# A change to a kernel

A Trainium2 kernel in raw Bass. Each change is traced through the code before it is run; then its result is given, and at the end why.

## The inputs

From the reference program:

~~~python
D_MODEL = 1024
BATCH = 1
SEQ = 256
DEPTH = 2
N_HEADS_MLA = 8
MLA_QK_NOPE = 64
MLA_QK_ROPE = 32
MLA_V = 64
MLA_Q_RANK = 768
MLA_KV_RANK = 256
MLA_QK = MLA_QK_NOPE + MLA_QK_ROPE
N_HEADS_SB = 8
SB_HEAD = 64
N_HEADS_MOBA = 8
MOBA_HEAD = 64
MOBA_BLOCK = 256
MOBA_TOPK = 3
MOBA_Q_CHUNK = 32
Q_BLOCK = 128
ROPE_THETA = 500000.0
PARTIAL_ROPE_DIM = MOBA_HEAD // 4
D_FF = 4 * D_MODEL
N_BRANCH = 3
EPS = 1e-6
NEG_INF = -1e30
W_MLA = N_HEADS_MLA * MLA_V
W_SB = N_HEADS_SB * SB_HEAD
W_MOBA = N_HEADS_MOBA * MOBA_HEAD
IN_SPLITS = (MLA_Q_RANK, MLA_KV_RANK, MLA_QK_ROPE, 3 * W_SB, 3 * W_MOBA, N_BRANCH * D_MODEL)
D_IN = sum(IN_SPLITS)
SPLIT_POINTS = [int(v) for v in np.cumsum(IN_SPLITS)[:-1]]
GRID_W = 64
CTX_LEN = 256
D_MIX = D_MODEL
W_F = D_MIX // 4
W_ATT = D_MIX // 4
W_CONV = D_MIX // 4
W_POOL = D_MIX // 4
HEAD_DIM = 64
N_HEADS = W_ATT // HEAD_DIM
N_KV_HEADS = N_HEADS // 2
GQA = N_HEADS // N_KV_HEADS
KV_DIM = N_KV_HEADS * HEAD_DIM
F_HEADS = 4
def setup_inputs(seed=0):
    out = dict(first_inputs(seed))
    for name, value in second_inputs(seed + 1).items():
        if name != "x":
            out[name + "_2"] = value
    return out
def setup_inputs(seed=0):
    import zlib
    import numpy as np
    out = dict(_drawn_inputs(seed))
    spreads = {}
    factors = {'norm1_g': 4.847,
     'q_norm_g': 8.0,
     'kv_norm_g': 8.0,
     'final_norm_g': 2.745,
     'ctx_2': 6.793,
     'b_mod_2': 2.819,
     'q_gain_2': 28.794,
     'k_gain_2': 29.594,
     'conv_b_2': 43.37,
     'pool_scale_2': 4.818}
    for name, (base, spread) in spreads.items():
        noise = np.random.default_rng([zlib.crc32(name.encode()), seed]).standard_normal(out[name].shape)
        drawn = base * np.exp(spread * noise) if base else spread * noise
        out[name] = __import__('jax').numpy.asarray(drawn.astype(out[name].dtype))
    for name, factor in factors.items():
        out[name] = (out[name] * factor).astype(out[name].dtype)
    return out
~~~

## The kernel

This version passes the check below. Parts that the changes do not touch are left out, as marked.

~~~python
from contextlib import ExitStack
from functools import partial
import numpy as np
import concourse.bass as bass
from concourse import mybir
F32 = mybir.dt.float32
F32R = mybir.dt.float32r
BF16 = mybir.dt.bfloat16
I32 = mybir.dt.int32
ACT = mybir.ActivationFunctionType
ALU = mybir.AluOpType
AX_X = mybir.AxisListType.X
# ... lines 13 to 18 left out
DEPTH = 2
HD = 64
# ... lines 21 to 25 left out
RAW = 5
CHUNK_RING = 3
SPLIT = 2
SLOT = KT * CW
# ... lines 30 to 39 left out
GB, WSB, GC, WMB, GA, WMLA, WOUT, FF = 22, 26, 28, 32, 34, 38, 40, 44
FF_ORDER = [("up", 0), ("up", 1), ("down", 0), ("up", 2), ("down", 1), ("up", 3), ("down", 2), ("down", 3)]
FF_STEPS = [(kind, q, c) for kind, q in FF_ORDER for c in range(4)]
N_CHUNKS = FF + len(FF_STEPS)
PAIR_STEP = [6, 8, 10, 12, 17, 19, 21, 23, 25, 27, 29, 31]
PAIR_LAG = 2
# ... lines 46 to 77 stand in the diff
SPREAD_STEP = 16
R_ADA, R_N1, R_N2, R_QN, R_KVN, R_MOD2 = 0, 48, 56, 64, 70, 72
N_ROWS = R_MOD2 + N_MOD2
GROUP_COLS = 16
def is_down(j):
    return j >= FF and FF_STEPS[j - FF][0] == "down"
# ... lines 84 to 91 left out
RING = [sum(units_of(i % N_CHUNKS) for i in range(g)) for g in range(DEPTH * N_CHUNKS + 1)]
DONE = [sum(max(1, units_of(i % N_CHUNKS)) for i in range(g)) for g in range(DEPTH * N_CHUNKS + 1)]
UP_NO = {FF + i: 4 * q + c for i, (kind, q, c) in enumerate(FF_STEPS) if kind == "up"}
DOWN_END = {q: FF + i + 1 for i, (kind, q, c) in enumerate(FF_STEPS) if kind == "down" and c == 3}
NORM1, NORM_Q, NORM_KV, NORM2 = range(4)
K_IDENT, K_ONES, K_TRI, K_BLK, K_PAST, K_NEG = (i * P for i in range(6))
# ... lines 98 to 129 left out
class Links:
    def __init__(self, engine, sem):
        self.engine, self.sem, self.n = engine, sem, 0
    def __call__(self, instruction):
        self.n += 1
        instruction.then_inc(self.sem, 1)
        self.engine.wait_ge(self.sem, self.n)
def row_products(pe, out, c, tiles, first, last):
    for j, (t, moving) in enumerate(tiles):
        product = pe.matmul(out[32 * j:32 * j + 32, :], c[:, t, :], moving, start=first, stop=last,
                            skip_group_check=True)
    return product
# ... lines 142 to 146 left out
class Memory:
# ... lines 148 to 153 left out
    def sem(self, name):
        s = self.stack.enter_context(self.nc.semaphore(f"{self.tag}_{name}"))
        self.sems.append(s)
        return s
# ... lines 158 to 167 left out
def first_layers(nc, a, keep):
    with ExitStack() as stack:
        m = Memory(nc, stack, "first")
        raw = [m.sb(f"raw{i}", [P, SLOT]) for i in range(RAW)]
# ... lines 172 to 212 left out
        start_ada = [raw[3][:], raw[4][:], raw[5], gate.rearrange("p k t -> p (k t)"), area[:, 12 * S:20 * S], raw[2][:],
                     raw[1][:], raw[3][:]]
        c_rows = area[0:3 * KT, 0:P]
        rows = [area[0:N_ROWS, (1 + l) * P:(2 + l) * P] for l in range(DEPTH)]
# ... lines 217 to 232 left out
        cols_ps = t_bank[0][:, 256:256 + DEPTH * N_ROWS]
        acc = [s_bank[0], s_bank[1], t_bank[0], o_bank]
        rows_ps = misc
        group_ps = misc[:, 0:GROUP_COLS]
        ssq = {n: (t_bank[1] if n in (NORM1, NORM2) else misc)[:, 0:S] for n in (NORM1, NORM_Q, NORM_KV, NORM2)}
        const_in, c_in, pos_in, rows_in = (m.sem(n) for n in ("const_in", "c_in", "pos_in", "rows_in"))
        x_in = m.sem("x_in")
        start_in = [m.sem(f"start_in{i}") for i in range(len(START_UNITS))]
        raw_in = [m.sem(f"raw_in{i}") for i in range(RAW + 1)]
        evacuated = [m.sem(f"evacuated{i}") for i in range(2)]
        x_turned, c_turned, c_expd, c_cleared, c_ready, cols_turned, cols_ready = (
            m.sem(n) for n in ("x_turned", "c_turned", "c_expd", "c_cleared", "c_ready", "cols_turned", "cols_ready"))
        pos_ready, pos_spread, ang_ready, sin_ready, table_ready = (
# ... lines 246 to 253 stand in the diff
        ident, ones = k[:, K_IDENT:K_IDENT + P], k[:, K_ONES:K_ONES + P]
        tri, past = k[:, K_TRI:K_TRI + P], k[:, K_PAST:K_PAST + P]
        eps_col = k[:, K_COL + COL_EPS:K_COL + COL_EPS + 1]
        one_col = k[:, K_ONES:K_ONES + 1]
        def diagonal(t):
# ... lines 259 to 279 stand in the diff
                return KT, QK
            if UQ <= j < UKV:
                return Q_RANK // P, 2 * QK
            if j == UKV:
                return KV_RANK // P, 1024
# ... lines 285 to 287 left out
        def source_of(j):
# ... lines 289 to 305 left out
            if j < FF:
                return "w_out", 0, (j - WOUT) * CW
            kind, q, c = FF_STEPS[j - FF]
            return ("w_ff1", 0, q * D + c * CW) if kind == "up" else ("w_ff2", q * D, c * CW)
# ... lines 310 to 312 left out
        def half_columns(g, half):
            nk, nc_ = shape_of(g % N_CHUNKS)
            n = nk // 2 * nc_
            return slice(half * n, half * n + n)
        def split_ahead(split, g, half):
            if g + SPLIT < DEPTH * N_CHUNKS:
                early = half_columns(g + SPLIT, 0).stop <= half_columns(g, 0).stop and units_of(g % N_CHUNKS) <= 2
# ... lines 320 to 322 left out
                    split(g + SPLIT, half)
        def landed(engine, item):
            buffer, n = place[item]
            engine.wait_ge(raw_in[buffer], 16 * (n + 1))
        def norms_before(j):
# ... lines 328 to 333 stand in the diff
            engine.wait_ge(evacuated[u % 2], u // 2 + 1)
        def pair_stage(j):
            return [(n, s) for s in (2, 1, 0) for n, at in enumerate(PAIR_STEP) if at + s * PAIR_LAG == j]
        def qkv(branch):
            return {SB: (sb_q, sb_k, sb_v), MB: (mb_q, mb_k, mb_v), MLA: (mla_q, mla_k, mla_v)}[branch]
# ... lines 339 to 344 left out
        rope_no = {j: n for n, j in enumerate(sorted(ropes))}
        def table(kind, which, lo, hi, n):
            t = {("mla", 0): keep.cos_mla, ("mla", 1): keep.sin_mla, ("mb", 0): keep.cos_mb,
                 ("mb", 1): keep.sin_mb}[kind, which]
            return t[lo:hi, :].rearrange("p (a t) -> p a t", a=1).broadcast_to([hi - lo, n, S])
        def split_high(act, g, half):
            landed(act, ("chunk", g))
# ... lines 352 to 356 left out
            c = half_columns(g, half)
            act.activation(w_hi[g % SPLIT][:, c], raw[g % CHUNK_RING][:, c], ACT.Copy).then_inc(hi_made, 1)
        def split_low(dve, g, half):
            dve.wait_ge(hi_made, 2 * g + half + 1)
            c = half_columns(g, half)
# ... lines 362 to 368 stand in the diff
        def group_columns(pe, n):
            pe.wait_ge(rows_copied, n + 1)
            sel = K_SEL + 4 if GROUPS[n][1] == "mod2" else K_SEL
            select_columns(pe, group_ps, row_sums, k[:, sel:sel + 4]).then_inc(columns_done, 1)
        def keep_group(dve, n):
            l, kind, g = GROUPS[n]
            dve.wait_ge(columns_done, n + 1)
            if kind == "mod2":
                picked = group_ps.rearrange("p (b h v) -> p h b v", b=4, h=2)
                kept = keep.mod2[:, l, 8 * g:8 * g + 8, :].rearrange("p (h b) v -> p h b v", h=2)
                bias = all_cols[:, l, R_MOD2 + 8 * g:R_MOD2 + 8 * g + 8].rearrange("p (h b) -> p h b", h=2)
                for v in range(2):
                    last = dve.tensor_tensor(kept[:, :, :, v], picked[:, :, :, v], bias, ALU.add)
            else:
                at = GROUP_COLS * g
# ... lines 384 to 389 stand in the diff
            link(dve.scalar_tensor_tensor(out=var[:], in0=var[:], scalar=-0.5, in1=rstd[:], op0=ALU.mult, op1=ALU.mult))
            link(dve.tensor_tensor(var[:], var[:], rstd[:], ALU.mult))
            link(dve.scalar_tensor_tensor(out=rstd[:], in0=var[:], scalar=1.5, in1=rstd[:], op0=ALU.add, op1=ALU.mult))
        def layer(l, next_x_ready):
            base = l * N_CHUNKS
            cols, mod = all_cols[:, l, :], all_mod[:, l, :]
            sq_ready, ssq_done, rstd_guess, ssq_used, full_ready, h_hi_made, h_ready = (
                m.sem(f"{n}{l}") for n in ("sq_ready", "ssq_done", "rstd_guess", "ssq_used", "full_ready", "h_hi_made", "h_ready"))
            lat_scaled, lat_hi_made, lat_ready = (m.sem(f"{n}{l}") for n in ("lat_scaled", "lat_hi_made", "lat_ready"))
            rope_swapped, rope_cos, rope_done, kpe_spread = (
                m.sem(f"{n}{l}") for n in ("rope_swapped", "rope_cos", "rope_done", "kpe_spread"))
            scores_done, second_done = (m.sem(f"{n}{l}") for n in ("scores_done", "second_done"))
            z_ready, max_ready, exp_ready, prob_ready = (
                m.sem(f"{n}{l}") for n in ("z_ready", "max_ready", "exp_ready", "prob_ready"))
            arg_ready, arg_exp, prob_t_ready, o_hi_made, o_ready = (
                m.sem(f"{n}{l}") for n in ("arg_ready", "arg_exp", "prob_t_ready", "o_hi_made", "o_ready"))
            gate_ready, merge_added, merged_hi, merged_ready = (
                m.sem(f"{n}{l}") for n in ("gate_ready", "merge_added", "merged_hi", "merged_ready"))
            ff_hi_made, ff_ready, x_ready = (m.sem(f"{n}{l}") for n in ("ff_hi_made", "ff_ready", "x_ready"))
            def tensor(pe):
                def products(j, outs, nk, first=None, frees=True, start=True, stop=True):
                    for t in range(nk):
                        if 2 * t in (0, nk):
                            pe.wait_ge(lo_made, 2 * (base + j) + 1 + (t > 0))
                        if first is not None:
                            pe.wait_ge(*first(t))
                        for n, (out, still, moving) in enumerate(outs):
                            pe.matmul(out, still[0](t), moving[0](t), start=start and t == n == 0, stop=False,
                                      skip_group_check=True)
                            pe.matmul(out, still[0](t), moving[1](t), start=False, stop=False,
                                      skip_group_check=True)
                            last = pe.matmul(out, still[1](t), moving[0](t), start=False,
                                             stop=stop and t == nk - 1, skip_group_check=True)
# ... lines 423 to 443 stand in the diff
                            pe.wait_ge(sq_ready, 4 * (norm == NORM2) + t // 2 + 1)
                        last = pe.matmul(ssq[norm], ones, sq[:, t, :], start=t == 0, stop=t == KT - 1)
                    last.then_inc(ssq_done, 1)
                def latent_squares(norm):
                    lo, hi = (0, 6) if norm == NORM_Q else (6, 8)
                    for t in range(lo, hi, 2):
                        wait_evacuated(pe, RING[base + QL + t // 2])
                    pe.wait_ge(ssq_used, norm)
                    pe.wait_ge(group_kept, groups_before(base + LAT_STEP[norm - NORM_Q]))
                    for t in range(lo, hi):
                        last = pe.matmul(ssq[norm], ones, sq[:, t, :], start=t == lo, stop=t == hi - 1)
                    last.then_inc(ssq_done, 1)
                def scores(n):
                    branch, pair = n // 4, n % 4
                    q, kk, _ = qkv(branch)
                    if pair == 0:
                        for j in {SB: range(QL), MB: range(MBV, UQ), MLA: ()}[branch]:
                            wait_evacuated(pe, RING[base + j])
                        if branch == MB:
                            pe.wait_ge(rope_done, rope_no[MBV - 1] + 1)
                        if branch == MLA:
                            for e in range(6):
                                wait_evacuated(pe, RING[base + UKV] + e)
# ... lines 467 to 532 left out
                def chunk(j):
# ... lines 534 to 559 left out
                    elif is_out(j):
# ... lines 561 to 565 left out
                    elif is_down(j):
                        _, q, c = FF_STEPS[j - FF]
# ... lines 568 to 570 left out
                    else:
                        first = None
                        if j in (0, FF):
                            first = lambda t: (h_ready, 8 * (j == FF) + t + 1)
# ... lines 575 to 579 left out
                for j in range(N_CHUNKS):
                    if j == FF:
                        sum_squares(NORM2)
                    for n, stage in pair_stage(j):
                        (scores, second_products, values)[stage](n)
                    if j == LAT_STEP[0]:
                        latent_squares(NORM_Q)
                    if j == LAT_STEP[1]:
# ... lines 588 to 597 stand in the diff
                    for t in range(0, KT, 2):
                        if norm == NORM2:
                            wait_evacuated(act, RING[base + WOUT + t // 2])
                        else:
                            act.wait_ge(x_ready, t // 2 + 1)
# ... lines 603 to 647 left out
                def evacuate(j):
                    if is_out(j) or WOUT <= j < FF or is_down(j):
                        return
                    for e in range(units_of(j)):
                        u = RING[base + j] + e
                        act.wait_ge(unit_done, DONE[base + j] + e + 1)
                        done, bank = evacuated[u % 2], dense[u % 2]
                        two = bank[:].rearrange("p (m t) -> p m t", m=2)
                        if j < SBV:
                            dst = (sb_q if j < SBK else sb_k)[:, 2 * (j % 2):2 * (j % 2) + 2, :]
                            act.activation(dst, two, ACT.Copy,
                                           scale=HEAD_SCALE if j < SBK else 1.0).then_inc(done, 1)
                        elif j in (SBV, SBV + 1, MBV, MBV + 1):
                            v, c = (sb_v, j - SBV) if j < QL else (mb_v, j - MBV)
                            act.activation(v[:, :, c * CW:(c + 1) * CW], two, ACT.Copy).then_inc(done, 1)
                        elif j == KPE:
                            act.activation(kpe[64:96, :], bank[64:96, 0:S], ACT.Copy).then_inc(done, 1)
                        elif j < KPE:
                            t = 2 * (j - QL)
                            act.activation(lat[:, t:t + 2, :], two, ACT.Copy)
                            act.activation(sq[:, t:t + 2, :], two, ACT.Square).then_inc(done, 1)
                        elif j < MBV:
                            act.activation(ropes[j][0], two, ACT.Copy,
                                           scale=HEAD_SCALE if j < MBK else 1.0).then_inc(done, 1)
                        elif j < UKV:
                            act.activation(mla_q[0:QK, 2 * (j - UQ):2 * (j - UQ) + 2, :], two[0:QK], ACT.Copy,
                                           scale=MLA_SCALE).then_inc(done, 1)
                        elif j == UKV and e < 4:
                            act.activation(mla_k[0:HD, 2 * e:2 * e + 2, :], two[0:HD], ACT.Copy).then_inc(done, 1)
                        elif j == UKV:
                            if e == 4:
                                act.wait_ge(kpe_spread, 1)
                            act.activation(mla_v[:, e - 4, :], bank[:], ACT.Copy).then_inc(done, 1)
                        elif j < WOUT:
                            t = 2 * ((j - GB) % 6)
                            if t == 0 and j > GB:
                                wait_evacuated(act, RING[base + j] - 1)
                            g = gate[:, t:t + 2, :]
                            act.activation(g, two, ACT.Exp, scale=-1.0).then_inc(done, 1)
# ... lines 687 to 689 left out
                        else:
                            n, (_, q, c) = UP_NO[j], FF_STEPS[j - FF]
                            act.activation(relu[n % 2], two, ACT.Relu).then_inc(done, 1)
# ... lines 693 to 696 left out
                            if c == 0 and q >= 2:
                                act.wait_ge(unit_done, DONE[base + DOWN_END[q - 2]])
# ... lines 699 to 727 left out
            def gpsimd(pool):
                for j in range(N_CHUNKS):
                    if j in ropes:
                        t, lo, hi, kind, _ = ropes[j]
                        n = t.shape[1]
                        pool.wait_ge(rope_swapped, rope_no[j] + 1)
                        pool.tensor_tensor(t, t, table(kind, 0, lo, hi, n), ALU.mult).then_inc(rope_cos, 1)
# ... lines 735 to 741 left out
                    if WMB <= j < GA or WMLA <= j < WOUT:
                        for e in range(2):
                            t = 4 * (j % 2) + 2 * e
                            wait_evacuated(pool, RING[base + j] + e)
                            pool.tensor_tensor(merged[:, t:t + 2, :], merged[:, t:t + 2, :], gated[:, t:t + 2, :],
                                               ALU.add).then_inc(merge_added, 1)
            def vector(dve, link):
# ... lines 749 to 753 left out
                def norm_x(n, norm):
                    if l or n:
                        rstd_end(norm, D)
                    dve.wait_ge(group_kept, GROUPS.index((l, "ada", 2 * n)) + 1)
# ... lines 758 to 787 left out
                def rope(j):
                    t, lo, hi, kind, swap = ropes[j]
                    n, no = t.shape[1], rope_no[j]
                    wait_evacuated(dve, RING[base + j])
# ... lines 792 to 796 left out
                    dve.tensor_tensor(t, t, other, ALU.add).then_inc(rope_done, 1)
# ... lines 798 to 834 left out
                def evacuate(j):
                    if j in ropes:
                        rope(j)
                    elif is_out(j):
                        first = {WSB: 0, WMB: 1, WMLA: 2}[j - j % 2]
                        dve.wait_ge(gate_ready, 4 * first + 4)
                        for e in range(2):
                            t, u = 4 * (j % 2) + 2 * e, RING[base + j] + e
                            dve.wait_ge(unit_done, DONE[base + j] + e + 1)
# ... lines 844 to 849 left out
                    elif WOUT <= j < FF:
                        u = RING[base + j]
                        dve.wait_ge(unit_done, DONE[base + j] + 1)
# ... lines 853 to 859 left out
                    elif is_down(j) and FF_STEPS[j - FF][1] == 3:
                        c = FF_STEPS[j - FF][2]
                        dve.wait_ge(unit_done, DONE[base + j + 1])
                        last = residual(2 * c, acc[c], 40)
                        if l + 1 < DEPTH:
                            last.then_inc(next_x_ready, 1)
                def residual(t, bank, gate_at):
                    for c in range(2):
                        last = dve.scalar_tensor_tensor(
                            out=keep.x[:, t + c, :], in0=bank[:, c * S:(c + 1) * S],
                            scalar=mod[:, gate_at + t + c:gate_at + t + c + 1], in1=keep.x[:, t + c, :],
                            op0=ALU.mult, op1=ALU.add)
# ... lines 872 to 876 left out
                for j in range(N_CHUNKS):
                    if j == FF:
# ... lines 879 to 881 left out
                    for n in groups_at(base + j, SELECT_LAG):
                        keep_group(dve, n)
                    if j == WOUT:
                        dve.wait_ge(group_kept, GROUPS.index((l, "ada", 1)) + 1)
                    split_ahead(partial(split_low, dve), base + j, 0)
                    evacuate(j)
                    split_ahead(partial(split_low, dve), base + j, 1)
                    for i, at in enumerate(LAT_STEP):
                        if at <= j <= at + 2:
                            (latent_root, latent_scale, latent_low)[j - at](NORM_Q + i)
                    if WMLA <= j < WOUT:
                        for e in range(2):
                            t = 4 * (j - WMLA) + 2 * e
                            dve.wait_ge(merged_hi, 2 * (j - WMLA) + e + 1)
# ... lines 896 to 901 stand in the diff
        first = layer(0, later[-1]["x_ready"])
        layers = [first, later]
        sq_ready, ssq_done, rstd_guess, ssq_used, x_ready = (
            first[-1][n] for n in ("sq_ready", "ssq_done", "rstd_guess", "ssq_used", "x_ready"))
        def const_col(c):
            return k[:, K_COL + c:K_COL + c + 1]
        with nc.Block() as block:
            @block.sync
            def _(sp):
                def load_start(i):
                    if i == 7:
                        sp.wait_ge(unit_summed, 1)
                    sp.dma_start(start_ada[i], a["w_ada"][0, i * P:(i + 1) * P, 0:SLOT]).then_inc(start_in[i], 16)
                def load(item):
# ... lines 916 to 923 stand in the diff
                        l, j = divmod(item[1], N_CHUNKS)
                        name, r0, c0 = source_of(j)
                        nk, ncol = shape_of(j)
                        src, dst = a[name][l, r0:r0 + nk * P, c0:c0 + ncol], view(raw[buffer], j)
                    else:
                        l, kind, i = item
                        if kind == "mod2" and buffer == RAW:
                            sp.wait_ge(values_done[l], 4 * MB + 4)
                        if kind == "mod2":
# ... lines 933 to 935 left out
                        dst = raw[buffer][:].rearrange("p (k c) -> p k c", k=2 if kind == "mod2" else 1)
                    sp.dma_start(dst, src.rearrange("(k p) c -> p k c", p=P)).then_inc(raw_in[buffer], 16)
                sp.dma_start(pos_i, a["positions"]).then_inc(pos_in, 16)
                for v, src in enumerate((a["c"][0], a["c_2"][0], a["c_ctx_2"])):
                    sp.dma_start(c_rows[v * KT:(v + 1) * KT, :], src.rearrange("(k p) -> k p", p=P)).then_inc(c_in, 16)
                sp.dma_start(k[:], a["consts1"]).then_inc(const_in, 16)
                for i in range(4):
                    load_start(i)
                sp.dma_start(x_tok, a["x"].rearrange("b (t p) d -> p (b t) d", p=P)).then_inc(x_in, 16)
                for l in range(DEPTH):
                    for name, at, n in (("b_ada", R_ADA, 48), ("norm1_g", R_N1, 8), ("norm2_g", R_N2, 8),
                                        ("q_norm_g", R_QN, 6), ("kv_norm_g", R_KVN, 2), ("b_mod_2", R_MOD2, N_MOD2)):
                        sp.dma_start(rows[l][at:at + n, :], a[name][l].rearrange("(k p) -> k p", p=P)).then_inc(
# ... lines 949 to 951 left out
                load(("chunk", 0))
                load_start(6)
                load_start(7)
                for item in stream[1:]:
                    load(item)
            @block.tensor
            def _(pe):
# ... lines 959 to 964 left out
                def start_unit(i):
                    pe.wait_ge(start_in[i], 16)
                    row_products(pe, rows_ps[:], keep.c_ada, [(i, start_ada[i][:, 512 * j:512 * j + 512]) for j in range(4)],
                                 i == 0, i == 7).then_inc(unit_summed, 1)
                pe.wait_ge(c_ready, 1)
# ... lines 970 to 979 left out
                pe.wait_ge(rows_in, 16 * 6 * DEPTH)
# ... lines 981 to 995 left out
            def _(act):
# ... lines 997 to 1013 left out
                act.activation(all_cols[:], cols_ps.rearrange("p (l r) -> p l r", l=DEPTH), ACT.Copy).then_inc(
# ... lines 1015 to 1027 left out
            def _(dve):
# ... lines 1029 to 1036 left out
                dve.tensor_tensor(keep.c_mod[:, :, 0:2], c_col[:, KT:3 * KT].rearrange("p (v k) -> p k v", v=2),
                                  c_ps[:, KT:3 * KT].rearrange("p (v k) -> p k v", v=2), ALU.mult).then_inc(c_ready, 1)
# ... lines 1039 to 1062 left out
            def _(pool):
                pool.memset(keep.c_ada[:], 0.0)
                pool.memset(keep.c_mod[:], 0.0).then_inc(c_cleared, 1)
# ... lines 1066 to 1075 left out
GRID_W = 64
# ... lines 1077 to 1080 left out
def constants_second():
# ... lines 1082 to 1085 left out
    at = np.where((i[:, None] % HD) < 32, n[None, :] // GRID_W, n[None, :] % GRID_W).astype(np.float32)
# ... lines 1087 to 1106 left out
def second_start(nc, a, keep, keep2):
    with ExitStack() as stack:
# ... lines 1109 to 1115 left out
        rows_in, ctx_in, const_in, turned, copied, cols_turned, cols_ready = (
            m.sem(n) for n in ("rows_in", "ctx_in", "const_in", "turned", "copied", "cols_turned", "cols_ready"))
        sq_ready, ssq_done, rstd_guess, act_link, dve_link = (
            m.sem(n) for n in ("sq_ready", "ssq_done", "rstd_guess", "act_link", "dve_link"))
# ... lines 1120 to 1122 left out
        with nc.Block() as block:
            @block.sync
            def _(sp):
                sp.dma_start(ctx_tok[:], a["ctx_2"].rearrange("b (t p) d -> p (b t) d", p=P)).then_inc(ctx_in, 16)
                for l in range(DEPTH):
                    at = l * N_ROWS2
# ... lines 1129 to 1137 left out
                sp.dma_start(rows[n_rows - KT:n_rows, :], a["final_norm_g"].rearrange("(k p) -> k p", p=P)).then_inc(
                    rows_in, 16)
                sp.dma_start(keep2.consts[:], a["consts2"]).then_inc(const_in, 16)
                sp.wait_ge(const_in, 16)
            @block.tensor
            def _(pe):
# ... lines 1144 to 1155 left out
                pe.wait_ge(rows_in, 16 * (8 * DEPTH + 1))
# ... lines 1157 to 1189 left out
def second_layer(nc, a, keep, keep2, l):
# ... lines 1191 to 1193 left out
    PARTS = SEQ2
    NH = 2 // PARTS
    with ExitStack() as stack:
        m = Memory(nc, stack, f"second{l}")
        raw = [m.sb(f"raw{i}", [P, KT, W2]) for i in range(RAW2)]
# ... lines 1199 to 1202 left out
        O_TILE = {0: 0, 1: 1, 6: 2, 7: 3, 2: 0, 3: 1, 4: 2, 5: 3}
# ... lines 1204 to 1237 left out
        small_in = m.sem("small_in")
        raw_in = [m.sem(f"raw_in{i}") for i in range(RAW2)]
        evacuated = [m.sem(f"evacuated{i}") for i in range(2)]
        hi_made, half_used, unit_done, blank, amp_ready, context_ready, pool_link = (
            m.sem(n) for n in ("hi_made", "half_used", "unit_done", "blank", "amp_ready", "context_ready", "pool_link"))
        lo_made = [m.sem(f"lo_made{i}") for i in range(2)]
        sq_ready, ssq_done, rstd_guess, ssq_used, full_ready, h_hi_made, h_ready = (
            m.sem(n) for n in ("sq_ready", "ssq_done", "rstd_guess", "ssq_used", "full_ready", "h_hi_made", "h_ready"))
        qk_scaled, qk_cos, qk_ready, k_moved = (m.sem(n) for n in ("qk_scaled", "qk_cos", "qk_ready", "k_moved"))
        qk_swapped = m.sem("qk_swapped")
        scores_done, second_done, values_done, max_ready, exp_ready, prob_ready, prob_t_ready, o_read = (
            m.sem(n) for n in ("scores_done", "second_done", "values_done", "max_ready", "exp_ready", "prob_ready",
                               "prob_t_ready", "o_read"))
        silu_soft, silu_log, silu_exp, result_ready, o_hi_made, o_ready = (
            m.sem(n) for n in ("silu_soft", "silu_log", "silu_exp", "result_ready", "o_hi_made", "o_ready"))
        act_link, dve_link = m.sem("act_link"), m.sem("dve_link")
        k = keep.consts
        k2 = keep2.consts
        ident, ones, blk = (k[:, c:c + P] for c in (K_IDENT, K_ONES, K_BLK))
# ... lines 1257 to 1262 left out
        units = parts("q") + (kv + parts("za") if ctx_out else parts("za") + kv)
# ... lines 1264 to 1310 left out
        def landed(engine, c):
            engine.wait_ge(raw_in[c % RAW2], 16 * (c // RAW2 + 1))
# ... lines 1313 to 1331 left out
        def result_part(key):
# ... lines 1333 to 1339 left out
            at = O_TILE[first + e * NH]
            return silu[gate][:, halves(e), 0:T], lambda part: (
                (own_hi, own_lo) if name == "zc" else (h_hi, h_lo))[part][:, at:at + NH, 0:T]
        with nc.Block() as block:
            @block.sync
            def _(sp):
                for c, i in enumerate(chunks):
                    if c >= RAW2:
                        for half in range(2):
                            wait_low(sp, c - RAW2, half)
# ... lines 1350 to 1353 left out
                    sp.dma_start(raw[c % RAW2][:], src.rearrange("(k p) c -> p k c", p=P)).then_inc(
                        raw_in[c % RAW2], 16)
                    if c == RAW2:
                        sp.dma_start(wf[:], a["w_fourier_2"][l].rearrange("(k p) c -> p k c", p=P)).then_inc(
                            small_in, 16)
                        sp.wait_ge(blank, 1)
# ... lines 1360 to 1364 left out
            def _(pe):
# ... lines 1366 to 1421 left out
                def unit(n):
# ... lines 1423 to 1440 left out
                    elif n in chunk_no:
# ... lines 1442 to 1444 left out
                        if name == "out":
                            if e == 0:
                                pe.wait_ge(o_ready, len(result_no))
                            at = e % PARTS
                        else:
                            at = e
# ... lines 1451 to 1478 left out
                    elif name == "fourier_seq":
                        for t in range(T // P):
                            wait_evacuated(pe, unit_no["fourier_head", t])
                        for i in range(NH):
                            for s in range(SEQ2):
                                for tt in range(TT):
                                    for part in range(2):
                                        at = K2_FN + (2 * tt + part) * S
# ... lines 1487 to 1512 left out
            def _(act):
                link = Links(act, act_link)
                def split(c, half):
# ... lines 1516 to 1522 left out
                    act.activation(w_hi[c % SPLIT][:, r, :], raw[c % RAW2][:, r, :], ACT.Copy).then_inc(hi_made, 1)
# ... lines 1524 to 1538 left out
                def high(key):
                    n = result_no[key]
                    part, place = result_part(key)
                    act.wait_ge(result_ready, n + 1)
                    act.activation(place(0), part, ACT.Copy).then_inc(o_hi_made, 1)
                def evacuate(n):
                    name, e = units[n]
                    bank, done = dense[n % 2], evacuated[n % 2]
# ... lines 1547 to 1647 left out
            def _(dve):
# ... lines 1649 to 1689 left out
                def head_norm(i):
                    lo, hi, w, _, unit = groups[i]
# ... lines 1692 to 1715 left out
                def low(key):
                    n = result_no[key]
                    part, place = result_part(key)
# ... lines 1719 to 1730 left out
                def evacuate(n):
                    name, e = units[n]
                    bank, done = dense[n % 2], evacuated[n % 2]
# ... lines 1734 to 1819 left out
        self.mod2 = m.sb("mod2", [P, DEPTH, N_MOD2, 2])
# ... lines 1821 to 1851 left out
        keep = Keep(Memory(nc, stack, "keep"))
# ... lines 1853 to 1856 left out
            keep.c_ada, keep.c_mod = (m.sb(n, [P, KT, 32]) for n in ("c_ada", "c_mod"))
# ... lines 1858 to 1885 left out
~~~

## The check

Each version is built for the chip and then run in the instruction-level simulator with its race detector on. The run must end, and the outputs must be finite and agree with the reference within bounds. A version can fail by a data race, a semaphore race, a deadlock, NaN or inf, wrong values, a read of memory that it has not written, or a refusal by the build. The simulator fills memory that was never written with NaN and refuses most reads of bytes that still belong to an earlier tile.

## Change 1, to the kernel above

~~~diff
--- before.py
+++ after.py
@@ -46,32 +46,33 @@
 SB, MB, MLA = range(3)
 N_MOD2 = 24
 START_UNITS = [(0, "ada", n) for n in range(8)]
-FF_BATCHES = ((0, 3), (4, 1), (8, 2), (12, 2), (16, 2), (20, 2))
-ADA_BATCHES = (((2, 3), (6, 3), (10, 2), (18, 2), (21, 2), (24, 2), (27, 2), (30, 2), (33, 2), (36, 2), (39, 2)),
-               ((0, 3), (5, 3), (9, 2), (18, 2), (22, 2), (26, 2), (30, 2)))
-ADA_UNITS = ([(0, "ada", n) for n in range(8, 24)] + [(1, "ada", n) for n in range(8)],
-             [(1, "ada", n) for n in range(8, 24)])
-THIRD_UNTIL = 9
-def batches():
-    out, slots = [], [0, 1, 2]
-    for l in range(DEPTH):
-        left = ADA_UNITS[l] + [(l, "mod2", n) for n in range(12)]
-        for step, n in [*ADA_BATCHES[l], *((FF + at, n) for at, n in FF_BATCHES)]:
-            took = [i for i in slots if i < 2 or step <= THIRD_UNTIL or step >= FF][:n]
-            slots = [i for i in slots if i not in took] + took
-            out.append((l * N_CHUNKS + step, left[:n], took))
-            left = left[n:]
-    return out
-BATCHES = batches()
-UNIT_STEP = {u: g for g, units, _ in BATCHES for u in units}
-UNIT_SLOT = {u: i for _, units, slots in BATCHES for u, i in zip(units, slots)}
-UNITS = START_UNITS + list(UNIT_STEP)
+L1 = N_CHUNKS
+TURNS = ([(FF, (0, "mod2", n), n) for n in range(3)] + [(FF + 4 + 3 * n, (0, "mod2", 3 + n), 2) for n in range(6)] +
+         [(L1, (0, "mod2", 9 + n), (2 + n) % 3) for n in range(3)] + [(L1 + FF, (1, "mod2", n), n) for n in range(3)] +
+         [(L1 + FF + 4 + 4 * ((n + 1) // 2), (1, "mod2", 3 + n), n % 3) for n in range(9)])
+FOLDS = ([(2 + 2 * n, (0, "ada", 8 + n), n % 2) for n in range(16)] +
+         [(FF + 2 + 2 * n, (1, "ada", n), n % 2) for n in range(8)] +
+         [(L1 + 4 + 2 * n, (1, "ada", 8 + n), n % 2) for n in range(16)])
+SUM_LAG = 2
 def group_of(unit):
     l, kind, n = unit
     return l, kind, n // (4 if kind == "mod2" else 8)
-GROUPS = list(dict.fromkeys(group_of(u) for u in UNITS))
-GROUP_UNITS = {g: [u for u in UNITS if group_of(u) == g] for g in GROUPS}
-GROUP_END = {g: UNIT_STEP.get(GROUP_UNITS[g][-1], -2) for g in GROUPS}
+FOLDED = [unit for _, unit, _ in FOLDS]
+FOLD_STEP = {unit: g for g, unit, _ in FOLDS}
+FOLD_GROUPS = list(dict.fromkeys(group_of(u) for u in FOLDED))
+FOLD_MEMBERS = {g: [u for u in FOLDED if group_of(u) == g] for g in FOLD_GROUPS}
+SUMS = sorted([(g, u) for g, u, _ in TURNS] + [(FOLD_STEP[m[-1]] + SUM_LAG, g) for g, m in FOLD_MEMBERS.items()],
+              key=lambda item: item[0])
+SUM_STEP = {item: g for g, item in SUMS}
+SUM_NO = {item: n for n, item in enumerate(START_UNITS + [("sum", *item) if item in FOLD_MEMBERS else item for _, item in SUMS])}
+UNIT_SLOT = {unit: slot for _, unit, slot in TURNS + FOLDS}
+USES = sorted([(g, u) for g, u, _ in TURNS] + [(g, u) for g, u, _ in FOLDS], key=lambda item: item[0])
+GROUPS = [(0, "ada", 0)] + list(dict.fromkeys(item if item in FOLD_MEMBERS else group_of(item) for _, item in SUMS))
+TURN_MEMBERS = {g: [u for _, u, _ in TURNS if group_of(u) == g] for g in GROUPS if g[1] == "mod2"}
+GROUP_LAST = {g: ("sum", *g) if g in FOLD_MEMBERS else TURN_MEMBERS[g][-1] for g in GROUPS[1:]}
+GROUP_LAST[GROUPS[0]] = START_UNITS[-1]
+GROUP_END = {g: SUM_STEP[g] if g in FOLD_MEMBERS else SUM_STEP[TURN_MEMBERS[g][-1]] for g in GROUPS[1:]}
+GROUP_END[GROUPS[0]] = -2
 SELECT_LAG = 1
 LOAD_LAG = 5
 LAT_STEP = (12, 15)
@@ -246,8 +247,8 @@
             m.sem(n) for n in ("pos_ready", "pos_spread", "ang_ready", "sin_ready", "table_ready"))
         neg_ready = m.sem("neg_ready")
         hi_made, lo_made, half_used, unit_done = (m.sem(n) for n in ("hi_made", "lo_made", "half_used", "unit_done"))
-        unit_summed, rows_copied, columns_done, group_kept = (
-            m.sem(n) for n in ("unit_summed", "rows_copied", "columns_done", "group_kept"))
+        unit_folded, unit_summed, rows_copied, columns_done, group_kept = (
+            m.sem(n) for n in ("unit_folded", "unit_summed", "rows_copied", "columns_done", "group_kept"))
         act_link, dve_link = m.sem("act_link"), m.sem("dve_link")
         values_done = [m.sem(f"values_done{l}") for l in range(DEPTH)]
         k = keep.consts
@@ -259,21 +260,26 @@
             return t.rearrange("p (b t) -> p b t", b=3)[:, 0:3:2, :]
         past2 = past.rearrange("p (a t) -> p a t", a=1).broadcast_to([P, 2, P])
         place, before, came = {}, {}, [[] for _ in raw]
-        for item in [("chunk", g) for g in range(DEPTH * N_CHUNKS)] + UNITS[len(START_UNITS):]:
+        for item in [("chunk", g) for g in range(DEPTH * N_CHUNKS)] + [unit for _, unit in USES]:
             buffer = item[1] % CHUNK_RING if item[0] == "chunk" else CHUNK_RING + UNIT_SLOT[item]
             place[item] = buffer, len(came[buffer])
             before[item] = came[buffer][-1] if came[buffer] else None
             came[buffer].append(item)
+        def heir(unit):
+            members = FOLD_MEMBERS[group_of(unit)]
+            return None if unit == members[-1] else members[members.index(unit) + 1]
+        def free_step(unit):
+            if unit not in FOLD_STEP:
+                return SUM_STEP[unit]
+            return FOLD_STEP[heir(unit)] if heir(unit) else SUM_STEP[group_of(unit)]
         def load_step(unit):
-            if before[unit] is None:
-                return 3
-            free = UNIT_STEP[before[unit]]
+            free = 3 - LOAD_LAG if before[unit] is None else free_step(before[unit])
             if place[unit][0] == RAW and unit[1] == "mod2":
                 free = max(free, unit[0] * N_CHUNKS + WMLA)
             return free + LOAD_LAG
         stream = []
         for g in range(DEPTH * N_CHUNKS):
-            stream += [unit for unit in UNITS[len(START_UNITS):] if load_step(unit) == g]
+            stream += [unit for _, unit in USES if load_step(unit) == g]
             stream.append(("chunk", g))
         def shape_of(j):
             if j == KPE:
@@ -328,6 +334,8 @@
             return 1 + sum(j > at for at in LAT_STEP) if j > LAT_STEP[0] else 0
         def groups_before(at):
             return sum(GROUP_END[g] + SELECT_LAG < at for g in GROUPS)
+        def step_of(group):
+            return SUM_STEP[group] if group in FOLD_MEMBERS else SUM_STEP[TURN_MEMBERS[group][0]]
         def groups_at(at, lag):
             return [n for n, g in enumerate(GROUPS) if GROUP_END[g] + lag == at]
         def wait_evacuated(engine, u):
@@ -362,7 +370,7 @@
             dve.tensor_tensor(w_lo[g % SPLIT][:, c], raw[g % CHUNK_RING][:, c], w_hi[g % SPLIT][:, c].bitcast(F32),
                               ALU.subtract).then_inc(lo_made, 1)
         def copy_rows(act, n):
-            act.wait_ge(unit_summed, UNITS.index(GROUP_UNITS[GROUPS[n]][-1]) + 1)
+            act.wait_ge(unit_summed, SUM_NO[GROUP_LAST[GROUPS[n]]] + 1)
             if n:
                 act.wait_ge(columns_done, n)
             act.activation(row_sums[:], rows_ps[:], ACT.Copy).then_inc(rows_copied, 1)
@@ -384,6 +392,18 @@
                 last = dve.tensor_tensor(in_columns(all_mod[:, l, at:at + GROUP_COLS]), in_blocks(group_ps),
                                          in_columns(all_cols[:, l, R_ADA + at:R_ADA + at + GROUP_COLS]), ALU.add)
             last.then_inc(group_kept, 1)
+        def fold(dve, unit):
+            landed(dve, unit)
+            w, factor = raw[place[unit][0]], keep.c_ada[:, unit[2] % 8, 0:1]
+            if unit == FOLD_MEMBERS[group_of(unit)][0]:
+                dve.wait_ge(c_ready, 1)
+                done = dve.tensor_scalar(w[:], w[:], factor, None, ALU.mult)
+            else:
+                older = FOLDED[FOLDED.index(unit) - 1]
+                dve.wait_ge(unit_folded, FOLDED.index(unit))
+                done = dve.scalar_tensor_tensor(out=w[:], in0=w[:], scalar=factor, in1=raw[place[older][0]][:],
+                                                op0=ALU.mult, op1=ALU.add)
+            done.then_inc(unit_folded, 1)
         def newton(dve, link, norm, dim, used):
             dve.tensor_scalar(var[:], ssq[norm], 1.0 / dim, EPS, ALU.mult, ALU.add).then_inc(*used)
             dve.wait_ge(used[0], norm + 1)
@@ -423,21 +443,28 @@
                         if frees and 2 * t + 2 == nk:
                             last.then_inc(half_used, 1)
                     return last
+                def free_rows(group):
+                    pe.wait_ge(group_kept, GROUPS.index(group))
+                    if norms_before(step_of(group) - base):
+                        pe.wait_ge(ssq_used, norms_before(step_of(group) - base))
                 def row_unit(unit):
-                    _, kind, i = unit
-                    members = GROUP_UNITS[group_of(unit)]
+                    _, _, i = unit
+                    members = TURN_MEMBERS[group_of(unit)]
                     landed(pe, unit)
                     if unit == members[0]:
-                        pe.wait_ge(group_kept, GROUPS.index(group_of(unit)))
-                        if norms_before(UNIT_STEP[unit] - base):
-                            pe.wait_ge(ssq_used, norms_before(UNIT_STEP[unit] - base))
+                        free_rows(group_of(unit))
                     w = raw[place[unit][0]]
-                    if kind == "mod2":
-                        tiles = [(2 * (i % 4) + j // 2, w[:, 512 * j:512 * j + 512]) for j in range(4)]
-                    else:
-                        tiles = [(i % 8, w[:, 512 * j:512 * j + 512]) for j in range(4)]
-                    row_products(pe, rows_ps[:], keep.c_mod if kind == "mod2" else keep.c_ada, tiles,
-                                 unit == members[0], unit == members[-1]).then_inc(unit_summed, 1)
+                    tiles = [(2 * (i % 4) + j // 2, w[:, 512 * j:512 * j + 512]) for j in range(4)]
+                    row_products(pe, rows_ps[:], keep.c_mod, tiles, unit == members[0], unit == members[-1]).then_inc(
+                        unit_summed, 1)
+                def group_sum(group):
+                    unit = FOLD_MEMBERS[group][-1]
+                    pe.wait_ge(unit_folded, FOLDED.index(unit) + 1)
+                    free_rows(group)
+                    w = raw[place[unit][0]]
+                    tiles = [(0, w[:, 512 * j:512 * j + 512]) for j in range(4)]
+                    row_products(pe, rows_ps[:], ones[:, 0:32].rearrange("p (a c) -> p a c", a=1), tiles, True,
+                                 True).then_inc(unit_summed, 1)
                 def sum_squares(norm):
                     for t in range(KT):
                         if t % 2 == 0:
@@ -588,10 +615,9 @@
                         latent_squares(NORM_KV)
                     for n in groups_at(base + j, SELECT_LAG):
                         group_columns(pe, n)
-                    for at, units, _ in BATCHES:
+                    for at, item in SUMS:
                         if at == base + j:
-                            for unit in units:
-                                row_unit(unit)
+                            (group_sum if item in FOLD_MEMBERS else row_unit)(item)
                     chunk(j)
             def scalar(act, link):
                 def squares(norm):
@@ -896,6 +922,9 @@
                             dve.tensor_tensor(h_lo[:, t:t + 2, :], merged[:, t:t + 2, :],
                                               h_hi[:, t:t + 2, :].bitcast(F32), ALU.subtract).then_inc(
                                                   merged_ready, 1)
+                    for at, unit, _ in FOLDS:
+                        if at == base + j:
+                            fold(dve, unit)
             return tensor, scalar, gpsimd, vector, dict(sq_ready=sq_ready, ssq_done=ssq_done, rstd_guess=rstd_guess,
                                                         ssq_used=ssq_used, x_ready=x_ready)
         later = layer(1, None)
@@ -916,8 +945,12 @@
                     buffer, n = place[item]
                     if n and item[0] == "chunk":
                         sp.wait_ge(lo_made, 2 * before[item][1] + 2)
+                    elif n and before[item] in FOLD_STEP and heir(before[item]):
+                        sp.wait_ge(unit_folded, FOLDED.index(heir(before[item])) + 1)
+                    elif n and before[item] in FOLD_STEP:
+                        sp.wait_ge(unit_summed, SUM_NO["sum", *group_of(before[item])] + 1)
                     elif n:
-                        sp.wait_ge(unit_summed, UNITS.index(before[item]) + 1)
+                        sp.wait_ge(unit_summed, SUM_NO[before[item]] + 1)
                     elif item != ("chunk", 0):
                         sp.wait_ge(unit_summed, len(START_UNITS))
                     if item[0] == "chunk":
~~~

### Trace

**1. Hunks in order.**
- Tables: `BATCHES`/`UNITS` become `TURNS` (mod2), `FOLDS` (ada), `SUMS`, `SUM_NO`, `USES`, `GROUPS`.
- Semaphore `unit_folded` is added.
- `place` runs over `USES`; `heir`, `free_step` and `load_step` place the loads in the SP stream.
- `step_of` is added; `copy_rows` counts by `SUM_NO`.
- `fold` is added on VectorE: `raw[3]`/`raw[4]` in place, scalar from `keep.c_ada`.
- PE: `free_rows`, `row_unit` for mod2 only, `group_sum` with `ones` into `rows_ps` (bank `misc`).
- Folds are called at the end of a VectorE step; SP `load` gets new waits.

**2. Tables by hand.** FF=44, so N_CHUNKS=76=L1. Ada folds of layer 0 run at 2,4,…,32 with sums at 18 and 34. `(1,"ada",0..7)` folds at 46..60, sum 62. The rest folds at 80..110, sums 96 and 112. Mod2 units run at 44×3, 48, 51, 54, 57, 60, 63, 76×3, then 120×3, 124, 128×2, 132×2, 136×2, 140×2. GROUPS is therefore (0,ada,0), (0,ada,1), (0,ada,2), (0,mod2,0) ending 48, (0,mod2,1) ending 60, (1,ada,0) at 62, (0,mod2,2) from 63 to 76, (1,ada,1), (1,ada,2), then three mod2 groups ending 124, 132, 140. No two groups overlap on `rows_ps`, so order of first use equals order of end.

**3. Do the counts agree?** PE walks `SUMS` by step in the same stable order that `SUM_NO` numbers, after eight start units. Group (0,ada,1) could be mistaken for start unit (0,ada,1); the `("sum", *item)` key separates them. Sum 18 raises `unit_summed` to 9, and `copy_rows(1)` waits for 8+1=9. Consistent.

**4. Is `misc` shared safely?** `rows_ps`, `group_ps` and the two latent `ssq` live there. Latents run at 12 and 15, and at 88 and 91 in layer 1; no row group is open then: 18 comes after, 76 ends before. `free_rows` waits `group_kept` for all earlier groups and, at 18, `ssq_used >= 3`. Group (0,mod2,2) stays open across the layer boundary, but `ssq` of NORM1 and NORM2 is in `t_bank[1]`. The tightest neighbour is sum 62, with columns at 63 issued before `row_unit` of mod2 unit 8; that unit is first in its group and waits `group_kept >= 6`, hence for (1,ada,0) to be kept. Nothing printed writes `misc` in between.

**5. Fold data hazards.** First trip, unit 8 at VectorE step 2: `landed(dve, unit)`, then `c_ready`, then an in-place multiply in `raw[3]`. `c_ready` is incremented by the `c_mod` product, and PE also takes it as cover for `c_ada`; the line writing `c_ada` is left out. Unit 9 waits `unit_folded >= 1`, which is the completion the Trainium skill's Vector page demands for a same-engine read after write, then reads `raw[3]` and writes `raw[4]`. Unit 10 goes into `raw[3]`: its DMA waits for `heir(8)`=9, `unit_folded >= 2`, so both the fold of 8 and the read by 9 are over. Last in group, unit 15 in `raw[4]`: PE waits `unit_folded >= 8`, and unit 17's DMA waits `SUM_NO["sum", 0,"ada",1]+1`=9. Unit 16 into `raw[3]` follows unit 14, whose heir 15 is folded. Each access has an ordering wait.

**6. Slot 2 (`raw[5]`).** Folds use slots 0 and 1 only, so `w[:]` is a full `[P, SLOT]`. Mod2 unit 2 loads at max(-2, 38)+5=43 behind `values_done[0] >= 8`. Does unit 9, loaded at 68 and consumed at 76, clash with layer 1 reusing that space? PE consumes it before chunk 0 of layer 1, and evacuations wait later `unit_done` values from the same in-order PE. The old schedule consumed slot 2 there up to step 9. Unit (1,mod2,2) loads at 119, behind `values_done[1]`.

**7. Deadlock: a load sits later in the stream than its use.** Fold at step s, normal case: its load is at stream position (s-2)+5 = s+3, behind chunk s+2. Chunk s+2 waits for the low split of chunk s-1, which VectorE makes at step s-3 through `split_ahead`. The load itself waits on the fold at s-2. Both precede the fold at s in VectorE's queue. Unit 8 is at position 3, behind chunks 0 to 2, which need only the start units. Unit 17 (s=20): before is unit 15, sum at 18, load at 23; the wait is for PE step 18, which needs the fold of step 16.

**8. Mixed stretch.** (1,ada,0) follows mod2 unit 0 (PE 44), load 49, fold 46; chunk 48 needs the split of 45, made at VectorE 43. Mod2 unit 4, used by PE at 51, loads at 53 behind (1,ada,2), which waits for the fold at 48; that fold needs only position 49, whose waits are for PE 44. Mod2 unit 3 is used at 48 and loaded at 49. Generally position p waits on steps no later than p-5, while turns need it at p-2 or later and folds at p-3 or later. End: (1,mod2,11) follows unit 8 (136), loads at 141, used at 140; chunk 140 needs the split of 137 at VectorE 135. Its group's columns follow at 141, below 152. No cycle.

**9. Consumers of groups.** Norm 2 at 44 needs (0,ada,2), kept at 35; WOUT at 40 needs (0,ada,1), kept at 19. Layer 1's first norm at 76 needs (1,ada,0), kept at 63; its later needs at 116 and 120 are kept at 97 and 113. All are earlier on VectorE.

**10. Values.** A fold makes w·c + older over the eight row tiles, factor index `unit[2] % 8` as the old `i % 8` tile; the ones product then sums partitions. Output blocks j cover the same 512 columns. Previously rows 32j+1..31 were zero, now all 32 rows equal the sum. Would `select_columns` multiply by 32? The contents of `K_SEL` are left out; mod2 tells its two values apart within each 32-row block by `K_SEL + 4`, which suggests single-row selection for ada too. This stays open but unlikely. Every row of `rows_ps` is written, with start and stop true on separate quadrants.

**11. Operands.** `scalar_tensor_tensor` takes two SBUF inputs from partition 0 and a [P,1] scalar, a form used elsewhere. `ones[:, 0:32]` as `[P,1,32]` gives a 32-column stationary operand. SBUF does not grow; one semaphore is added.

**12. Weighing.** The riskiest new access is the DMA over a fold buffer still read as `older`; `sp.wait_ge(unit_folded, FOLDED.index(heir(before[item])) + 1)` closes it. The remaining doubt is the unseen selector and any unseen use of the removed names. A pass is expected.

Verdict before the run: it passes the check (chance of passing: 82 in 100).

### Result

The version passed the check. It also gave the right result on a Trainium2 chip.

## Why change 1 passed

A near version deadlocked:

~~~text
DeadlockException: Deadlock detected!
simulate(): machine quiescent with 10 timeline(s) still parked — deadlock:
  Core 0: ACT waits for SP, SP waits for PE, PE waits for ACT.
  Core 0: ACT is stuck at I-9367 (EventSemaphore, just before kernel.py:368): first_raw_in0 (Sem113) is 16 and must be >= 32. SP I-92 (DMACopy, kernel.py:972) would add 16, but comes 1 instruction after I-90, where SP is stuck; 49 more instructions would add to it.
  Core 0: SP is stuck at I-90 (DMACopy, kernel.py:972): first_values_done0 (Sem145) is 0 and must be >= 8. PE I-1152 (Matmult, kernel.py:547) would add 1, but comes 363 instructions after I-767, where PE is stuck; 11 more instructions would add to it.
[cut]
~~~

From that version to this one:

~~~diff
--- before.py
+++ after.py
@@ -274,7 +274,5 @@
             return FOLD_STEP[heir(unit)] if heir(unit) else SUM_STEP[group_of(unit)]
         def load_step(unit):
-            if before[unit] is None:
-                return 3
-            free = free_step(before[unit])
+            free = 3 - LOAD_LAG if before[unit] is None else free_step(before[unit])
             if place[unit][0] == RAW and unit[1] == "mod2":
                 free = max(free, unit[0] * N_CHUNKS + WMLA)
~~~

The place that could most easily have broken is the first load from `stream` into `raw[5]`, which no load but that of start unit 2 fills before that. In the new `TURNS`, slot 2's first user is `(0, "mod2", 2)`, used at step 44. SP issues in order, and for a mod2 unit in that buffer it first runs `sp.wait_ge(values_done[l], 4 * MB + 4)`, that is 8.

The eighth value product belongs to pair 7: `PAIR_STEP` 23 plus 2 × `PAIR_LAG` gives PE step 27. So the load must stand in the stream behind the chunks PE needs to get there.

`free = 3 - LOAD_LAG if before[unit] is None else free_step(before[unit])` gives -2, lets the next test raise it to `WMLA`=38, and returns 43. The first folds, with the same -2, still load at 3.

The near version returned 3 at once, skipping that test. The load then stood ahead of chunk 3. Its message shows this: SP I-90 has `values_done0` at 0 and needs 8; ACT needs `first_raw_in0` at 32, the second use of buffer 0, likely chunk 3, whose copy is likely I-92; PE waits for ACT.

The kernel before had the same early return, but its step-2 batch put an ada unit in slot 2 first, so `values_done` was not awaited there. The rule comes from the code and the message.

The trace in hindsight. The forecast was right. Step 6 decided it: "loads at max(-2, 38)+5=43 behind `values_done[0] >= 8`" is the line the near version lacked. Step 6 asked only about overwriting; step 8's bound, positions waiting on steps no later than p-5, covers the deadlock, since the eighth value product is at PE step 27. Step 12 ranked another access riskiest.

Step 11's "a form used elsewhere" is not borne out by printed lines: `newton` has two SBUF inputs but an immediate scalar, and `residual` has a [P,1] scalar but `bank` as input. Step 10 rested on the left-out selector and the left-out filling of `c_ada`; step 5 also on the latter. The passing result settles both doubts and the operand form.

To carry over. When a change reassigns buffer slots, find each slot's new first user and check that its place in the in-order load stream comes after the chunks needed to satisfy every wait in front of that load, including where there is no earlier user.
